# A change to a kernel

A Trainium2 kernel in Tile. Each change is traced through the code before it is run; then its result is given, and at the end why.

## The inputs

From the reference program:

~~~python
D_MODEL = 1024
BATCH = 1
SEQ = 256
DEPTH = 1
MLA_HEADS = 8
MLA_Q_LORA = 384
MLA_KV_LORA = 256
MLA_DN = 64
MLA_DR = 32
MLA_DV = 64
ROPE_THETA = 10000.0
Q_BLOCK = 128
SSM_HEADS = 16
SSM_HEAD_DIM = 64
SSM_D_INNER = SSM_HEADS * SSM_HEAD_DIM
SSM_GROUPS = 4
SSM_STATE = 64
SSM_CONV = 5
SSM_CHUNK = 128
SSM_CONV_DIM = SSM_D_INNER + 2 * SSM_GROUPS * SSM_STATE
CNV_CH = 512
CNV_WIDTH = 31
N_EXPERTS = 32
TOP_K = 4
D_FF = 1024
SWIGLU_LIMIT = 7.0
SWIGLU_ALPHA = 1.702
MOE_BLOCK = 128
DN_ALPHA = (2 * DEPTH) ** 0.25
DN_BETA = (8 * DEPTH) ** -0.25
IN_SIZES = (MLA_Q_LORA, MLA_KV_LORA, MLA_DR,
            SSM_D_INNER, SSM_CONV_DIM, 2 * SSM_HEADS,
            CNV_CH, CNV_CH,
            3 * D_MODEL)
N_IN = sum(IN_SIZES)
kernel_name = "hybrid_mla_ssd_conformer_moe_deepnorm"
~~~

The reference program's inputs, by name, type and shape:

~~~text
x: float32 [1, 256, 1024]
w_in: float32 [1, 1024, 7360]
b_in: float32 [1, 7360]
mla_q_norm: float32 [1, 384]
mla_kv_norm: float32 [1, 256]
mla_w_uq: float32 [1, 384, 768]
mla_w_ukv: float32 [1, 256, 1024]
w_br_attn: float32 [1, 512, 1024]
ssm_conv_w: float32 [1, 5, 1536]
ssm_conv_b: float32 [1, 1536]
ssm_dt_bias: float32 [1, 2, 16]
ssm_a_log: float32 [1, 2, 16]
ssm_d: float32 [1, 16]
ssm_norm: float32 [1, 1024]
w_br_ssm: float32 [1, 1024, 1024]
cnv_dw_w: float32 [1, 31, 512]
cnv_dw_b: float32 [1, 512]
cnv_ln_g: float32 [1, 512]
cnv_ln_b: float32 [1, 512]
w_br_conv: float32 [1, 512, 1024]
b_br_conv: float32 [1, 1024]
w_out: float32 [1, 1024, 1024]
ln1_g: float32 [1, 1024]
ln1_b: float32 [1, 1024]
router_w: float32 [1, 1024, 32]
router_b: float32 [1, 32]
moe_w_gate_up: float32 [1, 32, 1024, 2048]
moe_b_gate_up: float32 [1, 32, 2048]
moe_w_down: float32 [1, 32, 1024, 1024]
moe_b_down: float32 [1, 32, 1024]
ln2_g: float32 [1, 1024]
ln2_b: float32 [1, 1024]
~~~

## The kernel

This version passes the check below. Parts that the changes do not touch are left out, as marked.

~~~python
from contextlib import ExitStack
import numpy as np
import concourse.bass as bass
import concourse.tile as tile
from concourse import mybir
from concourse._compat import with_exitstack
F32 = mybir.dt.float32
F32R = mybir.dt.float32r
I32 = mybir.dt.int32
U32 = mybir.dt.uint32
AF = mybir.ActivationFunctionType
ALU = mybir.AluOpType
AX = mybir.AxisListType
PSUM = bass.MemoryType.PSUM
P = 128
D = 1024
S = 256
KT = D // P
HEADS = 8
DN, DR, DV = 64, 32, 64
QL, KVL = 384, 256
G = 4
NE = 32
FF = 1024
CAP = 64
TINY = 32
TOP = CAP + TINY
SL = 2 * TOP
LIMIT = 7.0
SIG_ALPHA = 1.702
DN_ALPHA = 2.0 ** 0.25
RSQRT_SEED = float(0x5F3759DF)
SCALE = (DN + DR) ** -0.5
UB = 8
NAHEAD = 4
NR = (11, 12, 14, 18, 19)
SLOTS = (9, 10, *range(9), *range(11, NR[4]))
XK = 2
LOW_POOL = tuple(u for u in range(3, 82) if u % 3 or u > 60 and u % 2)
MANUAL = {mybir.EngineType.PE}
OFF = dict(cq=0, ckv=384, kr=640, z=672, xbc=1696, dt=3232, a=3264, g=3776,
           ga=4288, gs=5312, gc=6336)
def _swap(c):
    return np.concatenate([c[16:32], c[0:16]])
SEQ = """
# ... lines 46 to 54 left out
ORDER = [(w.rstrip("0123456789"), int(w[len(w.rstrip("0123456789")):])) for w in SEQ.split()]
N_MIX = ORDER.index(("end", 0))
# ... lines 57 to 59 left out
    def proj(off):
        cols = off + r(P) if np.isscalar(off) else off
        for kt in range(KT):
            blocks.append(("w_in", kt * P, cols))
# ... lines 64 to 108 left out
BLOCKS, B_MIX = _plan()
NU = -(-len(BLOCKS) // UB)
VEC = {}
def _vec_plan():
    n = 0
    for name, w in (("b_g", 4), ("b_z", 8), ("b_gc", 8), ("b_ga", 8), ("b_gs", 8), ("cw5", 60), ("cb5", 12),
                    ("cw31", 128), ("clg", 4), ("clb", 4),
                    ("b_a", 4), ("b_xbc", 12), ("b_cq", 3), ("b_ckv", 2), ("b_kr", 1), ("cb31", 4),
                    ("qn", 3), ("kvn", 2), ("sn", 8), ("sd", 8), ("bbc", 8), ("lng", 8), ("lnb", 8)):
        VEC[name] = (n, w)
        n += w
    return n
NV = _vec_plan()
CST = {}
# ... lines 123 to 125 left out
    def add(name, a, part=0):
        a = np.asarray(a, np.float32)
        CST[name] = (part, n[part], a.shape[1])
        n[part] += a.shape[1]
        cols[part].append(a)
# ... lines 131 to 139 left out
    pos = np.arange(S, dtype=np.float32)
# ... lines 141 to 148 left out
    slot = np.stack([p % CAP, p % TINY, p % TINY + CAP, p + TOP, p + TOP + P], 1) + 1
# ... lines 150 to 153 left out
def tile_trunk(ctx, tc, xT_d, xn_d, wf_d, vec_d, row_d, rw_d, cst_d, cst2_d, rope_d, ln1_d, ln2_d,
               bgu_d, bdn_d, wgu_d, wdn_d, out_d):
    nc = tc.nc
    V, A, T, PO = nc.vector, nc.scalar, nc.tensor, nc.gpsimd
    p0 = ctx.enter_context(tc.tile_pool(name="p0", bufs=1))
    psums = ExitStack()
    psp = psums.enter_context(tc.tile_pool(name="psp", bufs=1, space=PSUM))
    def mm(name, shape=None):
        return psp.tile(shape or [P, 512], F32, tag="mm", name=name, bufs=4)
    def sm(name, shape=None):
        return psp.tile(shape or [P, 512], F32, tag="sm", name=name, bufs=4)
    cst = [p0.tile(list(CONSTS.shape), F32, name="cst"), None]
    def C(name, a=0, b=None):
        i, o, w = CST[name]
        return cst[i][:, o + a:o + (w if b is None else b)]
    def W(name, i):
        o, _ = VEC[name]
        return vec[:, o + i:o + i + 1]
    def WR(name):
        o, w = VEC[name]
        return vec[:, o:o + w]
    rings = {}
    def slot(n, name, shape, dt=F32):
        return rings[n].tile(shape, dt, tag=f"r{n}", name=name, bufs=1)
    def open_ring(name, lo, hi):
        pool = ctx.enter_context(tc.tile_pool(name=name, bufs=1, side="right", reuse_waits="tile"))
        rings.update({n: pool for n in range(lo, hi)})
    open_ring("ring", 0, NR[0])
    wps, frs, xhs, mix, early = [ExitStack() for _ in range(5)]
    wp = wps.enter_context(tc.tile_pool(name="wp", bufs=1))
    fr = frs.enter_context(tc.tile_pool(name="fr", bufs=1))
    fx = xhs.enter_context(tc.tile_pool(name="fx", bufs=1))
    m1 = mix.enter_context(tc.tile_pool(name="m1", bufs=1, side="right"))
    m0 = early.enter_context(tc.tile_pool(name="m0", bufs=1, side="right"))
    vec = wp.tile([P, NV], F32, name="vec")
    xraw = slot(0, "xraw", [P, KT, S])
    xh = fx.tile([P, KT, S], F32R, name="xh")
    xl = fx.tile([P, KT, S], F32R, name="xl")
    last = {}
# ... lines 193 to 195 left out
    def unit(u):
        if u not in units:
            raw = wp.tile([P, UB, P], F32, tag="raw", name=f"raw{u}", bufs=3)
            last["sp"] = nc.sync.dma_start(raw, wf_d[u].rearrange("p (b n) -> p b n", n=P))
            h = wp.tile([P, UB, P], F32R, tag="wh", name=f"wh{u}", bufs=3)
            l = wp.tile([P, UB, P], F32R, tag="wl", name=f"wl{u}", bufs=3)
# ... lines 202 to 212 left out
    def nxt(n=1):
        b = state["b"]
        state["b"] = b + n
        h, l = unit(b // UB)
        i = b % UB
        assert i + n <= UB
        if n == 1:
            return h[:, i], l[:, i]
        return (h[:, i:i + n].rearrange("p b n -> p (b n)"),
                l[:, i:i + n].rearrange("p b n -> p (b n)"))
# ... lines 223 to 230 left out
    cst[1] = m1.tile(list(CONSTS2.shape), F32, name="cst2")
    row = wp.tile([P, 3 * NE], F32, name="row")
    nc.sync.dma_start(row, row_d)
    def ln_tiles(pool, name):
        return [(pool.tile([P, 5], F32, name=f"{name}mv{c}"), pool.tile([P, 2, 6], F32, name=f"{name}st{c}"))
                for c in range(2)]
# ... lines 237 to 240 left out
    def acc3(ps, nk, mh, ml):
        for k in range(nk):
            wh, wl = nxt()
            T.matmul(ps, wh, mh(k), start=(k == 0), stop=False)
            T.matmul(ps, wh, ml(k), start=False, stop=False)
            T.matmul(ps, wl, mh(k), start=False, stop=(k == nk - 1))
    def rsqrt(r, v, t):
        V.tensor_scalar(r.bitcast(I32), v.bitcast(I32), -0.5, RSQRT_SEED, op0=ALU.mult, op1=ALU.add)
        for _ in range(3):
            V.tensor_mul(t, r, v)
            V.scalar_tensor_tensor(t, t, -0.5, r, op0=ALU.mult, op1=ALU.mult)
            V.scalar_tensor_tensor(r, t, 1.5, r, op0=ALU.add, op1=ALU.mult)
    def proj(name):
        ps = mm(name, [P, S])
        acc3(ps, KT, lambda k: xh[:, k], lambda k: xl[:, k])
        return ps
    def split(dst_h, dst_l, src):
        A.copy(dst_h, src)
        last["dve"] = V.tensor_sub(dst_l, src, dst_h.bitcast(F32))
    nh = sum(VEC["clb"])
    V.tensor_scalar_mul(vec[:, 0:nh], vec[:, 0:nh], 0.5)
    cvh = fr.tile([P, 4, S], F32R, name="cvh")
    cvl = fr.tile([P, 4, S], F32R, name="cvl")
    ssh = fr.tile([P, 8, S], F32R, name="ssh")
    ssl = fr.tile([P, 8, S], F32R, name="ssl")
    oth = fr.tile([P, 4, S], F32R, name="oth")
    otl = fr.tile([P, 4, S], F32R, name="otl")
    def tmp(name, shape=None, tag="t1", bufs=4, dt=F32, pool=None):
        return (pool or m1).tile(shape or [P, S], dt, tag=tag, name=name, bufs=bufs)
    UW, RW = S + 31, S + 28
# ... lines 271 to 279 left out
    xps = [m0.tile([P, S + 4], F32, name=f"xp{c}") for c in range(3)]
# ... lines 281 to 289 left out
    cq = m0.tile([P, 5, S], F32, name="cq")
    cqh = m0.tile([P, 5, S], F32R, name="cqh")
    cql = m0.tile([P, 5, S], F32R, name="cql")
    nc.sync.dma_start(tab, rope_d)
    dtv = m1.tile([P, 2, NE], F32, name="dtv")
    av = m1.tile([P, 2, NE], F32, name="av")
    rr = m1.tile([P, 2, NE], F32, name="rr")
    csT = m1.tile([64, S], F32R, name="csT")
    selr = m1.tile([P, NE], F32R, name="selr")
    def colsum(name, t):
        ps = sm(name, [P, 2])
        for c in range(2):
            T.matmul(ps[:, c:c + 1], t[:, c * P:(c + 1) * P], C("ones", 0, 1), start=True, stop=True)
        return ps
    def fold(name, src):
        t = tmp(name)
        V.tensor_reduce(t, src.rearrange("p c n -> p n c"), axis=AX.X, op=ALU.add)
        return t
    def spread(name, col):
        ps = sm(name, [P, S])
        for c in range(2):
            T.matmul(ps[:, c * P:(c + 1) * P], col[:, c:c + 1].to_broadcast([P, P]), C("ident"),
                     start=True, stop=True)
        return ps
    def rstd(name, ps, n, eps):
        w = m1.tile([P, 3, 2], F32, tag="rst", name=name + "w", bufs=4)
        V.tensor_scalar(w[:, 0], ps, 1.0 / n, eps, op0=ALU.mult, op1=ALU.add)
        rsqrt(w[:, 1], w[:, 0], w[:, 2])
        return w[:, 1]
    def do_cnv(c):
        pa = proj(f"pa{c}")
        at = tmp(f"cav{c}")
        A.activation(at, pa, AF.Identity, bias=W("b_a", c), scale=1.0)
# ... lines 323 to 325 left out
        A.activation(th, pg, AF.Tanh, bias=W("b_g", c), scale=0.5)
# ... lines 327 to 338 left out
        py = sm(f"cvy{c}", [P, S])
# ... lines 340 to 349 left out
        acc = tmp(f"xacc{t}", tag="xacc", bufs=3, pool=m0)
# ... lines 351 to 355 left out
        dst = xs[:, t] if t < 8 else bmat[:, t - 8] if t < 10 else cmat[:, t - 10]
        V.scalar_tensor_tensor(dst, th, 1.0, acc, op0=ALU.add, op1=ALU.mult)
    def do_dt(_):
        sc = m0
# ... lines 360 to 363 left out
        dtr = sc.tile([P, 2, NE], F32, name="dtr")
        V.tensor_tensor(dtr, pdt, dtb.unsqueeze(1).to_broadcast([P, 2, NE]), op=ALU.add)
        ee = sc.tile([P, 2, NE], F32, name="ee")
        A.activation(ee, dtr, AF.Abs)
        A.activation(ee, ee, AF.Exp, scale=-1.0)
        sv = sc.tile([P, 2, NE], F32, name="sv")
# ... lines 370 to 372 left out
        zz = sc.tile([P, 2, NE], F32, name="zz")
        V.tensor_mul(zz, sv, sv)
        qq = sc.tile([P, 2, NE], F32, name="qq")
# ... lines 376 to 378 left out
        V.scalar_tensor_tensor(qq, qq, 1.0, sv, op0=ALU.add, op1=ALU.mult)
        V.tensor_scalar(dtr, dtr, 0.0, 0.5, op0=ALU.max, op1=ALU.mult)
        V.tensor_add(dtv, dtr, qq)
        V.tensor_scalar_mul(dtv, dtv, 2.0)
        na = sc.tile([P, NE], F32, name="na")
# ... lines 384 to 389 left out
        for c in range(2):
# ... lines 391 to 397 left out
            r2 = sc.tile([P, 2, NE], F32, name=f"r2{c}")
# ... lines 399 to 407 left out
    def do_cq(t):
        pc = proj(f"pc{t}")
        A.activation(cq[:, t], pc, AF.Identity, bias=W("b_cq", t) if t < 3 else W("b_ckv", t - 3), scale=1.0)
    def do_kr(_):
        pk = proj("pkr")
        kro = tmp("kro")
        V.scalar_tensor_tensor(kro[0:64], pk[0:64], W("b_kr", 0)[0:64], tab[0:64], op0=ALU.add, op1=ALU.mult)
        A.activation(kro[64:96], pk[64:96], AF.Identity, bias=W("b_kr", 0)[64:96], scale=1.0)
        dts.append(kro)
        yield
        pkk = sm("pkk", [P, S])
        T.matmul(pkk, C("addm")[0:64], kro[0:64], start=True, stop=True)
        A.copy(krr, pkk)
# ... lines 421 to 429 left out
        for (lo, n, gn), r in zip(parts, rs):
# ... lines 431 to 433 left out
    def do_z(t):
        pz = proj(f"pz{t}")
        if not szs:
            szs.append(slot(8, "sz", [P, 8, S]))
        sz = szs[0]
        th = tmp(f"zth{t}")
        A.activation(th, pz, AF.Tanh, bias=W("b_z", t), scale=0.5)
        zv = tmp(f"zv{t}")
        A.activation(zv, pz, AF.Identity, bias=W("b_z", t), scale=0.5)
        V.scalar_tensor_tensor(sz[:, t], th, 1.0, zv, op0=ALU.add, op1=ALU.mult)
    def do_v(_):
        pv = [mm(f"pv{c}") for c in range(2)]
        for k in range(2):
            wh, wl = nxt(4)
            for c in range(2):
                lh = cqh[:, 3 + k, c * P:(c + 1) * P]
                ll = cql[:, 3 + k, c * P:(c + 1) * P]
                T.matmul(pv[c], lh, wh, start=(k == 0), stop=False)
                T.matmul(pv[c], lh, wl, start=False, stop=False)
                T.matmul(pv[c], ll, wh, start=False, stop=(k == 1))
        for c in range(2):
            A.copy(vt[:, c], pv[c])
    def do_qk(j):
        for i in range(2):
            pq = mm(f"pq{j}{i}", [P, S])
            acc3(pq, 3, lambda k: cqh[:, k], lambda k: cql[:, k])
            n_, r_ = (slice(0, 64), slice(64, 128)) if i == 0 else (slice(64, 128), slice(0, 64))
            A.copy(qts[n_, j, i], pq[n_])
            V.tensor_mul(qts[r_, j, i], pq[r_], tab[r_])
            A.copy(kts[r_, j, i], krr[r_])
        pkn = mm(f"pkn{j}", [P, S])
        acc3(pkn, 2, lambda k: cqh[:, 3 + k], lambda k: cql[:, 3 + k])
        A.copy(kts[0:64, j, 0], pkn[0:64])
        A.copy(kts[64:128, j, 1], pkn[64:128])
# ... lines 468 to 506 left out
    def do_mid(_):
        early.close()
        m2s.append(mix.enter_context(tc.tile_pool(name="m2", bufs=1, side="right", reuse_waits="tile")))
# ... lines 510 to 558 left out
        py = sm(f"py{g}", [P, 2, S])
# ... lines 560 to 589 left out
    def do_conf(_):
# ... lines 591 to 593 left out
        w = m1.tile([P, 2], F32, name="cvm")
# ... lines 595 to 597 left out
        V.tensor_tensor(cacc, cacc, rm.unsqueeze(1).to_broadcast([P, 4, S]), op=ALU.subtract)
# ... lines 599 to 605 left out
        V.tensor_tensor(cacc, cacc, r.unsqueeze(1).to_broadcast([P, 4, S]), op=ALU.mult)
# ... lines 607 to 613 left out
    def do_g(d):
        for key in ("gc", "ga", "gs"):
            pg = proj(f"pg_{key}{d}")
            th = fr.tile([P, S], F32, tag="gth", name=f"th_{key}{d}", bufs=3 * NAHEAD)
            A.activation(th, pg, AF.Tanh, bias=W("b_" + key, d), scale=0.5)
            if key == "gc":
                PO.tensor_scalar_add(th, th, 1.0)
            gths[(key, d)] = th
            yield
# ... lines 623 to 643 left out
    pre = {}
    def ring_tile(name, n=None):
        if n is None:
            n = nload[0]
            nload[0] += 1
        return slot(SLOTS[n % NR[4]], f"ew{n}_{name}", [P, 2048])
    def do_pre(n):
        e, u = divmod(n, 12)
        assert n == nload[0]
        t, src = ring_tile(f"{e}_{u}"), rows_of(e, u)
        extra.extend([lambda a=a: nc.sync.dma_start(t[:, a:a + 1024], src[:, a:a + 1024]) for a in (0, 1024)])
        pre[(e, u)] = shaped(t, u)
    def rows_of(e, u):
        return wgu_v[e, u] if u < 8 else wdn_v[e, (u - 8) // 2, u % 2]
    def shaped(t, u):
        return t if u < 8 else t.rearrange("p (k n) -> p k n", k=2)
    def load(e, u, n=None, eng=nc.sync):
        if (e, u) in pre:
            return pre.pop((e, u))
        t = ring_tile(f"{e}_{u}", n)
        eng.dma_start(t, rows_of(e, u))
        return shaped(t, u)
    nx, m2s, ys, dts, gths, att, mx, late, szs = [0], [], [], [], {}, {}, [], {}, []
    steps = dict(cnv=do_cnv, x=do_x, dt=do_dt, cq=do_cq, kr=do_kr, cqn=do_cqn, z=do_z, v=do_v, qk=do_qk,
                 att=do_att, mid=do_mid, ssd=do_ssd, nrm=do_norm, conf=do_conf, g=do_g, pre=do_pre, br=do_br)
    live = {}
    def advance(kind, i):
        if (kind, i) in live:
            next(live[kind, i], None)
        else:
            live[kind, i] = steps[kind](i) or iter(())
            next(live[kind, i], None)
# ... lines 676 to 679 left out
    lnp = ctx.enter_context(tc.tile_pool(name="lnp", bufs=1, side="right"))
    rw = lnp.tile([P, KT, NE], F32, name="rw")
    bgu_t = lnp.tile([P, 1024], F32R, name="bgu_t")
    bdn_t = lnp.tile([P, 512], F32R, name="bdn_t")
    rcs = lnp.tile([P, 2, NE], F32, name="rcs")
    lnr = lnp.tile([16, P], F32, name="lnr")
    lgb = lnp.tile([P, 2, KT], F32, name="lgb")
    V.tensor_copy(lgb.rearrange("p i k -> p (i k)"), vec[:, VEC["lng"][0]:VEC["lng"][0] + 2 * KT])
    def hi_lo(name):
        return [lnp.tile([P, 2048], F32R, tag="hl" + x, name=name + x, bufs=1) for x in "hl"]
# ... lines 690 to 697 left out
    def biases():
        for t_, d_, n in ((bgu_t, bgu_d, 1024), (bdn_t, bdn_d, 512)):
            b_ = wp.tile([P, UB, P], F32, tag="raw", name=f"bst{n}", bufs=3).rearrange("p b n -> p (b n)")[:, 0:n]
            nc.sync.dma_start(b_, d_)
            A.copy(t_, b_)
            V.tensor_sub(t_[64:128], b_[64:128], t_[64:128].bitcast(F32))
    def router_weights():
        w2 = fr.tile([P, S], F32, tag="gth", name="rwb", bufs=3 * NAHEAD).rearrange("p (k e) -> p k e", k=KT)
        V.tensor_tensor(w2, rw, lgb[:, 1].unsqueeze(2).to_broadcast([P, KT, NE]), op=ALU.mult)
        V.tensor_reduce(rcs[:, 1], w2.rearrange("p k e -> p e k"), axis=AX.X, op=ALU.add)
        V.tensor_tensor(rw, rw, lgb[:, 0].unsqueeze(2).to_broadcast([P, KT, NE]), op=ALU.mult)
        V.tensor_reduce(rcs[:, 0], rw.rearrange("p k e -> p e k"), axis=AX.X, op=ALU.add)
        ps = sm("prcs", [P, 2, NE])
        T.matmul(ps, C("ones"), rcs, start=True, stop=True)
        V.tensor_copy(rcs, ps)
        V.tensor_add(rcs[:, 1], rcs[:, 1], row[:, 2 * NE:3 * NE])
# ... lines 714 to 725 left out
    xp_ = ctx.enter_context(tc.tile_pool(name="xnp", bufs=1, side="right", reuse_waits="tile"))
    xn = xp_.tile([P, 2, D], F32, name="xn")
# ... lines 728 to 731 left out
    held = []
    def out(group, c, ns):
        for kk, wh, wl in group:
            for i, (st, mv) in enumerate(((mxh, wh), (mxh, wl), (mxl, wh))):
                for n in ns:
                    T.matmul(pw[c][n], st[:, kk, c * P:(c + 1) * P], mv[:, n * 512:(n + 1) * 512],
                             start=(kk == 0 and i == 0), stop=(kk == 7 and i == 2))
# ... lines 739 to 750 left out
    def ln_steps(mv, st):
        r, v, t = mv[:, 3:4], mv[:, 1:2], mv[:, 2:3]
        steps = [lambda: V.bn_aggr(mv[:, 0:2], st), lambda: V.tensor_scalar_add(v, v, 1e-5),
                 lambda: V.tensor_scalar(r.bitcast(I32), v.bitcast(I32), -0.5, RSQRT_SEED,
                                         op0=ALU.mult, op1=ALU.add)]
        for _ in range(3):
            steps += [lambda: V.tensor_mul(t, r, v),
                      lambda: V.scalar_tensor_tensor(t, t, -0.5, r, op0=ALU.mult, op1=ALU.mult),
                      lambda: V.scalar_tensor_tensor(r, t, 1.5, r, op0=ALU.add, op1=ALU.mult)]
        return steps
    def zip_run(*lists):
        for i in range(max(map(len, lists))):
            for l in lists:
                if i < len(l):
                    l[i]()
# ... lines 766 to 773 left out
    mo = ctx.enter_context(tc.tile_pool(name="mo", bufs=1, reuse_waits="tile"))
    nh_, nl_ = [t.rearrange("p (c n) -> p c n", c=2) for t in hi_lo("n")]
    acc = xn
    x1t = [mo.tile([P, KT, SL], F32, tag="xg", name=f"x1t{c}", bufs=2)[:, :, 0:P] for c in range(2)]
    blt = mo.tile([P, NE, 2], F32R, name="blt")
    Gm = [mo.tile([P, NE], F32, name=f"Gm{c}") for c in range(2)]
    rank = [mo.tile([P, NE], F32, name=f"rank{c}") for c in range(2)]
    rankT = mo.tile([P, S], F32R, name="rankT")
    cnt = mo.tile([P, NE + 1], I32, name="cnt")
    size = mo.tile([P, NE], I32, name="size")
    base = mo.tile([P, NE], F32, name="base")
    idr = mo.tile([P, P], F32R, name="idr")
    ohp = [mo.tile([P, 2, SL], F32R, tag="ohp", name="ohp0", bufs=2)]
    chain = ExitStack()
    ch = chain.enter_context(tc.tile_pool(name="ch", bufs=1, reuse_waits="tile"))
    pl, prk = [None, None], [None, None]
    Pm = [ch.tile([P, NE], F32, name=f"Pm{c}") for c in range(2)]
    eq = [ch.tile([P, 4, NE], F32, name=f"eq{c}") for c in range(2)]
    v8 = [ch.tile([P, 8], F32, name=f"v8{c}") for c in range(2)]
    ge = [ch.tile([P, 4], F32, name=f"ge{c}") for c in range(2)]
    gs = [ch.tile([P, 2], F32, name=f"gs{c}") for c in range(2)]
    nrm = None
    def residual(c, n):
        ns = slice(n * 512, (n + 1) * 512)
        V.scalar_tensor_tensor(xn[:, c, ns], pw[c][n], 0.5, xn[:, c, ns], op0=ALU.mult, op1=ALU.add)
    def bns(c, n):
        V.bn_stats(lnv[c][1][:, n], xn[:, c, n * 512:(n + 1) * 512])
    def ln_row(i):
        pb = bank(i, f"lnr{i}", [P, 4, P])
        for k in range(4):
            r = i * 4 + k
            T.matmul(pb[:, k], C("ident")[0:16, r:r + 1].to_broadcast([16, P]), lnr, start=True, stop=True)
        return pb.rearrange("p a b -> p (a b)")
    def turn(c):
        for hf in range(2):
            ptp = mm(f"x1tp{c}{hf}", [P, 4, P])
            for k in range(4):
                kk = hf * 4 + k
                T.transpose(ptp[:, k], xn[:, c, kk * P:(kk + 1) * P], C("ident"))
            A.copy(x1t[c][:, hf * 4:hf * 4 + 4], ptp)
    def raw_logits(c, ks=range(KT)):
        if pl[c] is None:
            pl[c] = sm(f"plg{c}", [P, NE])
        for k in ks:
            T.matmul(pl[c], x1t[c][:, k], rw[:, k], start=(k == 0), stop=(k == KT - 1))
    def norm(c):
        mv = lnv[c][0]
        V.scalar_tensor_tensor(mv[:, 4:5], mv[:, 0:1], -1.0, mv[:, 3:4], op0=ALU.mult, op1=ALU.mult)
        A.activation(nrm[c], xn[:, c], AF.Identity, bias=mv[:, 4:5], scale=mv[:, 3:4])
    def low(c, n, eng):
        h = slice(n * 512, (n + 1) * 512)
        eng.tensor_tensor(nl_[:, c, h], nrm[c][:, h], nh_[:, c, h].bitcast(F32), op=ALU.subtract)
    def choose(c):
        lg = ch.tile([P, NE], F32, tag="lg", name=f"lg{c}", bufs=1)
        i8 = ch.tile([P, 8], U32, name=f"i8{c}")
        f8 = ch.tile([P, 8], F32, name=f"f8{c}")
        mv = lnv[c][0]
        return [
            lambda: V.scalar_tensor_tensor(lg, pl[c], mv[:, 3:4], rcs[:, 1], op0=ALU.mult, op1=ALU.add),
            lambda: V.scalar_tensor_tensor(lg, rcs[:, 0], mv[:, 4:5], lg, op0=ALU.mult, op1=ALU.add),
            lambda: V.max(v8[c], lg),
            lambda: V.max_index(i8, v8[c], lg),
            lambda: V.tensor_copy(f8, i8),
            lambda: V.tensor_tensor(eq[c], C("iota_e").unsqueeze(1).to_broadcast([P, 4, NE]),
                                    f8[:, 0:4].unsqueeze(2).to_broadcast([P, 4, NE]), op=ALU.is_equal),
            lambda: V.tensor_reduce(Pm[c], eq[c].rearrange("p k e -> p e k"), axis=AX.X, op=ALU.add)]
    def ranks(c):
        if c == 0:
            prk[0] = sm("prk0", [P, NE])
        T.matmul(prk[c], C("uf"), Pm[c], start=(c == 0), stop=True)
        if c == 0:
            prk[1] = sm("prk1", [P, NE])
            T.matmul(prk[1], C("ones"), Pm[0], start=True, stop=False)
    def exps(c):
        A.mul(gs[c][:, 0:1], v8[c][:, 0:1], -1.0)
        A.activation(ge[c], v8[c][:, 0:4], AF.Exp, bias=gs[c][:, 0:1], scale=1.0, accum_out=gs[c][:, 1:2])
    def gates(c):
        gq = eq[c]
        V.reciprocal(gs[c][:, 1:2], gs[c][:, 1:2])
        V.tensor_scalar_mul(ge[c], ge[c], gs[c][:, 1:2])
        V.tensor_tensor(gq, eq[c], ge[c].unsqueeze(2).to_broadcast([P, 4, NE]), op=ALU.mult)
        V.tensor_reduce(Gm[c], gq.rearrange("p k e -> p e k"), axis=AX.X, op=ALU.add)
    def onehot(dst, c, e0):
        V.tensor_tensor(dst[:, c, 0:P].rearrange("p (r s) -> p r s", r=2),
                        C("iota_s", 0, CAP).unsqueeze(1).to_broadcast([P, 2, CAP]),
                        rank[c][:, e0:e0 + 2].unsqueeze(2).to_broadcast([P, 2, CAP]), op=ALU.is_equal)
    def onehot_small(dst, c, e):
        V.tensor_scalar(small(dst, c, e), C("iota_s", 0, TINY), base[:, e:e + 1], rank[c][:, e:e + 1],
                        op0=ALU.add, op1=ALU.is_equal)
    def wide(t, c, e):
        return t[:, c, (e % 2) * CAP:(e % 2 + 1) * CAP]
    def small(t, c, e):
        return t[:, c, P + (e % 2) * TINY:P + (e % 2 + 1) * TINY]
    def gather(dst, oh, k0, name):
        n = oh.shape[-1]
        pt = sm(f"pgx{name}{k0}", [P, 2, n])
        for k in (k0, k0 + 1):
            for c in range(2):
                for i, src in enumerate((nh_, nl_)):
                    T.matmul(pt[:, k - k0], src[:, c, k * P:(k + 1) * P], oh[:, c],
                             start=(c == 0 and i == 0), stop=(c == 1 and i == 1))
        for k in (k0, k0 + 1):
            xcopy(dst(k), pt[:, k - k0], k, k // 2 % 2)
    def xcopy(dst, src, k, vector=False):
        if vector:
            V.tensor_scalar(dst, src, lgb[:, 0, k:k + 1], lgb[:, 1, k:k + 1], op0=ALU.mult, op1=ALU.add)
        else:
            A.activation(dst, src, AF.Identity, scale=lgb[:, 0, k:k + 1], bias=lgb[:, 1, k:k + 1])
    def gather_first(c, hf):
        for k in range(4):
            kk = 4 * hf + k
            T.matmul(pgd[hf][:, k], nrm[c][:, kk * P:(kk + 1) * P], ohp[0][:, c, 0:P].bitcast(F32),
                     start=(c == 0 and k == 0), stop=(c == 1 and k == 3))
    def sizes(e):
        return [nc.values_load(size[0:1, e:e + 1], engines=g, min_val=0, max_val=2,
                               skip_runtime_bounds_check_because="a sum of two comparisons of a count")
                for g in ((ENG.PE,), (ENG.Activation, ENG.DVE), (ENG.PE, ENG.Activation, ENG.DVE))]
    def more_columns(e, both, pg, rows):
        with tc.If(both > 1):
            for k in range(KT):
                for c in range(2):
                    for i, src in enumerate(rows):
                        oh = small(ohp[0], c, e)
                        l = src[c][:, k * P:(k + 1) * P]
                        T.matmul(pg[:, k], l, oh.bitcast(F32) if len(rows) == 1 else oh,
                                 start=(c == 0 and i == 0), stop=(c == 1 and i == len(rows) - 1))
            for k in range(KT):
                xcopy(small(xg0, k, e), pg[:, k], k)
    def bias_lhs(e):
        bl = mo.tile([P, 2, CAP], F32R, tag="bl", name=f"bl{e}", bufs=2)
        V.tensor_copy(bl, blt[:, e].bitcast(F32).unsqueeze(2).to_broadcast([P, 2, CAP]))
        return bl.rearrange("p a b -> p (a b)")
    ENG = mybir.EngineType
    PO.memset(rankT.bitcast(F32), 0.0)
    with tc.manual_schedule():
        def part(c, n):
            out(held, c, (n,))
        def stats(c, n):
            residual(c, n)
            bns(c, n)
# ... lines 914 to 927 left out
        lnt = ch.tile([P, 2, D], F32, name="lnt")
        nrm = [ch.tile([P, D], F32, name=f"nrm{c}") for c in range(2)]
# ... lines 930 to 952 left out
        V.tensor_scalar(base, pn, float(CAP), float(CAP), op0=ALU.is_gt, op1=ALU.mult)
        few = ch.tile([P, NE], F32, tag="lg", name="few", bufs=1)
        V.tensor_scalar(few, pn, float(TINY), None, op0=ALU.is_gt)
        V.scalar_tensor_tensor(size, pn, float(CAP), few, op0=ALU.is_gt, op1=ALU.add)
# ... lines 957 to 959 left out
        xg0 = mo.tile([P, KT, SL], F32, tag="xg", name="xg0", bufs=2)
# ... lines 961 to 979 left out
        cmx = ch.tile([P, 1], F32, name="cmx")
# ... lines 981 to 993 left out
    ex = ctx.enter_context(tc.tile_pool(name="ex", bufs=1, reuse_waits="tile"))
    psums.close()
    pse = ctx.enter_context(tc.tile_pool(name="pse", bufs=1, space=PSUM, reuse_waits="tile"))
    def bank(i, name, shape=None):
        return pse.tile(shape or [P, 512], F32, tag=f"g{i}", name=name, bufs=1)
    def sm(name, shape=None):
        return pse.tile(shape or [P, 512], F32, tag="sm", name=name, bufs=2)
    def quarter(w, h, q):
        return w.rearrange("p (g n) -> p g n", g=2)[:, :, h * 512 + q * 256:h * 512 + (q + 1) * 256]
    def gate_tiles(name):
        return [ex.tile([P, 256], F32, tag=t, name=f"{t}{name}", bufs=b) for t, b in (("gv", 2), ("sg", 2), ("uv", 3))]
    def swiglu_into(tiles, ps):
        gv, sg, uv = tiles
        V.tensor_scalar_min(gv, ps[:, 0:256], LIMIT)
        A.activation(sg, gv, AF.Tanh, scale=0.5 * SIG_ALPHA)
        V.tensor_scalar(uv, ps[:, 256:512], LIMIT, -LIMIT, op0=ALU.min, op1=ALU.max)
        V.scalar_tensor_tensor(gv, sg, 1.0, gv, op0=ALU.add, op1=ALU.mult)
        V.scalar_tensor_tensor(uv, uv, 1.0, gv, op0=ALU.add, op1=ALU.mult)
    def gate_mm(pgs, lhs, e):
        for c in range(2):
            l = lhs(c).bitcast(F32)
            n = l.shape[-1]
            for h in range(P // n):
                T.matmul(pgs[h * n:(h + 1) * n], l, Gm[c][:, e:e + 1], start=(c == 0), stop=(c == 1))
    def slots(sc, pbr, slot_, e):
        if slot_ == 1:
            V.tensor_scalar(sc, pbr[:, 0:S], base[:, e:e + 1], C("slot", 1, 2), op0=ALU.subtract, op1=ALU.is_equal)
        else:
            V.tensor_scalar(sc, pbr[:, 0:S], C("slot", slot_, slot_ + 1), None, op0=ALU.is_equal)
    def swiglu(ps, name):
        gv = ex.tile([P, 256], F32, tag="gv", name=f"gv{name}", bufs=2)
        V.tensor_scalar_min(gv, ps[:, 0:256], LIMIT)
        sg = ex.tile([P, 256], F32, tag="sg", name=f"sg{name}", bufs=2)
        A.activation(sg, gv, AF.Tanh, scale=0.5 * SIG_ALPHA)
        uv = ex.tile([P, 256], F32, tag="uv", name=f"uv{name}", bufs=3)
        V.tensor_scalar(uv, ps[:, 256:512], LIMIT, -LIMIT, op0=ALU.min, op1=ALU.max)
        V.scalar_tensor_tensor(gv, sg, 1.0, gv, op0=ALU.add, op1=ALU.mult)
        V.scalar_tensor_tensor(uv, uv, 1.0, gv, op0=ALU.add, op1=ALU.mult)
        return uv
    def alternate(uv, j):
        return uv.rearrange("t (p j) -> t j p", j=2)[:, j]
    def turned(uv, name, pT=None):
        if pT is None:
            pT = sm(f"pT{name}", [P, 2, P])
        for j in range(2):
            T.transpose(pT[:, j], alternate(uv, j), C("ident"))
        hT = ex.tile([P, 2, P], F32, tag="hT", name=f"hT{name}", bufs=4)
        A.activation(hT, pT, AF.Copy, scale=0.5)
        return hT
    def gate_slots(lhs, e, name):
        pgs = sm(f"pgs{name}", [P, 1])
        for c in range(2):
            l = lhs(c).bitcast(F32)
            n = l.shape[-1]
            for h in range(P // n):
                T.matmul(pgs[h * n:(h + 1) * n], l, Gm[c][:, e:e + 1], start=(c == 0), stop=(c == 1))
        gsl = ex.tile([P, 2], F32, tag="gsl", name=f"gsl{name}", bufs=4)[:, 0:1]
        V.tensor_copy(gsl, pgs)
        return gsl
    def scatter_lhs(e, slot_, sc, name):
        pbr = sm(f"pbr{name}", [P, S])
        T.matmul(pbr, idr[:, e:e + 1].to_broadcast([P, P]), rankT, start=True, stop=True)
        slots(sc, pbr, slot_, e)
    def weigh(pY, gsl, yh, yl):
        A.activation(yh, pY, AF.Copy, scale=gsl)
        V.scalar_tensor_tensor(yl, pY, gsl, yh.bitcast(F32), op0=ALU.mult, op1=ALU.subtract)
    def scatter(pos, c, sc, ys, start=True):
        for i, y in enumerate(ys):
            for n in range(2):
                r = slice(n * 64, (n + 1) * 64)
                T.matmul(pos[n], sc[r, c * P:(c + 1) * P], y[r], start=(start and i == 0), stop=(i == 1))
    def add(c, n, po):
        dst = acc[:, c, n * 512:(n + 1) * 512]
        V.tensor_add(dst, dst, po)
    def flush(prev, cs=(0, 1)):
        if prev:
            e, sc, yh, yl = prev
            for c in cs:
                pos = [sm(f"pos{e}{c}{n}") for n in range(2)]
                scatter(pos, c, sc, (yh, yl))
                for n in range(2):
                    add(c, n, pos[n])
    def grp(t, g):
        return t[g * TINY:(g + 1) * TINY]
    def hint(e):
        if e == LATE - 1:
            tc.mark_branch_hint_location("overflow", hint="LikelyTaken",
                                         engines=(ENG.PE, ENG.Activation, ENG.DVE))
    def expert(e, oh, xg, bl, wt, prev, cur, fill):
        pe, da, both = first if e == 0 else sizes(e)
        lo = (e % 2) * CAP
        s_ = slice(lo, lo + CAP)
        x_ = slice(P + (e % 2) * TINY, P + (e % 2 + 1) * TINY)
        _, sc, yh, yl = cur
        if e == 1:
            more_columns(e, both, bank(5, f"pgs{e}", [P, KT, TINY]), ([nh_[:, c] for c in range(2)], [nl_[:, c] for c in range(2)]))
        pL = [bank(2 + q, f"pGL{e}{q}") for q in range(2)]
        pS = bank(4, f"pGS{e}")
        def up_many(k0):
            if k0 == 0:
                for q in range(2):
                    T.matmul(pL[q], bl, bgu_t[:, q * 512:(q + 1) * 512], start=True, stop=False)
            for k in (k0, k0 + 1):
                for q in range(2):
                    for h in range(2):
                        T.matmul(pL[q][h * 64:(h + 1) * 64].rearrange("p (g n) -> p g n", g=2),
                                 xg[:, k, s_], quarter(wt[k], h, q), start=False, stop=(k == KT - 1))
        def up_four(k0):
            if k0 == 0:
                for g, (h, q) in enumerate(QUARTERS):
                    T.matmul(grp(pS, g), bl[:, g * TINY:(g + 1) * TINY].bitcast(F32),
                             bgu_t[:, q * 512:(q + 1) * 512].bitcast(F32), start=True, stop=False)
            for k in (k0, k0 + 1):
                for g, (h, q) in enumerate(QUARTERS):
                    T.matmul(grp(pS, g).rearrange("p (g n) -> p g n", g=2), xg[:, k, x_],
                             quarter(wt[k], h, q), start=False, stop=(k == KT - 1))
        for k0 in range(0, KT, 2):
            with tc.If(pe > 0):
                up_many(k0)
            with tc.If(pe != 1):
                up_four(k0)
            if k0 <= 2:
                flush(prev, (k0 // 2,))
            elif k0 == 4:
                aux = bank(5, f"aux{e}", [P, S + 2])
                T.matmul(aux[:, 0:S], idr[:, e:e + 1].to_broadcast([P, P]), rankT, start=True, stop=True)
                gate_mm(aux[:, S:S + 1], lambda c: wide(oh, c, e), e)
                gate_mm(aux[:, S + 1:S + 2], lambda c: small(oh, c, e), e)
                gsl = ex.tile([P, 2], F32, tag="gsl", name=f"gsl{e}", bufs=4)
                V.tensor_copy(gsl, aux[:, S:S + 2])
        uv = [gate_tiles(f"{e}_{q}") for q in range(2)]
        with tc.If(da > 0):
            for q in range(2):
                swiglu_into(uv[q], pL[q])
        uv.append(gate_tiles(f"{e}_2"))
        with tc.If(da != 1):
            swiglu_into(uv[2], pS)
        fill()
        pY = [bank(i, f"pY{e}{i}") for i in range(2)]
        pTL = bank(2, f"pTL{e}", [P, 2, 2, P])
        pTS = bank(4, f"pTS{e}", [P, 2, P])
        hT = [ex.tile([P, 2, P], F32, tag="hT", name=f"hT{e}{i}", bufs=4) for i in range(3)]
        with tc.If(both > 0):
            hint(e)
            T.matmul(pY[0], bl, bdn_t, start=True, stop=False)
            for q in range(2):
                for j in range(2):
                    T.transpose(pTL[:, q, j], alternate(uv[q][2], j), C("ident"))
                A.activation(hT[q], pTL[:, q], AF.Copy, scale=0.5)
            slots(sc, aux, 0, e)
            for b in range(2):
                for h in range(2):
                    for j in range(2):
                        for n in range(2):
                            T.matmul(pY[0][n * 64:(n + 1) * 64], hT[b][:, j, h * CAP:(h + 1) * CAP],
                                     wt[KT + 2 * b + h][:, j, n * 512:(n + 1) * 512],
                                     start=False, stop=(b == 1 and h == 1 and j == 1))
            weigh(pY[0], gsl[:, 0:1], yh, yl)
        with tc.If(both > 1):
            for c in range(2):
                pos = [sm(f"pom{e}{n}") if c == 0 else bank(2 + n, f"pom{e}{n}") for n in range(2)]
                scatter(pos, c, sc, (yh, yl))
                for n in range(2):
                    add(c, n, pos[n])
        with tc.If(both != 1):
            hint(e)
            for n in range(2):
                T.matmul(grp(pY[1], 2 * n), bl[:, n * CAP:n * CAP + TINY].bitcast(F32), bdn_t.bitcast(F32),
                         start=True, stop=False)
            for j in range(2):
                T.transpose(pTS[:, j], alternate(uv[2][2], j), C("ident"))
            A.activation(hT[2], pTS, AF.Copy, scale=0.5)
            for b in range(2):
                for h in range(2):
                    down_quarter(pY[1], hT[2], wt[KT + 2 * b + h], b, h)
            slots(sc, aux, 1, e)
            weigh(pY[1], gsl[:, 1:2], yh, yl)
    QUARTERS = [(h, q) for h in range(2) for q in range(2)]
    def down_quarter(pY, hT, w, b, h):
        g = 2 * h + b
        for j in range(2):
            for n in range(2):
                T.matmul(grp(pY, 2 * n + j), hT[:, j, g * TINY:(g + 1) * TINY],
                         w[:, j, n * 512:(n + 1) * 512],
                         start=(j == 1 and (b, h) == (0, 0)), stop=((b, h) == (1, 1)))
    def pe_order():
        return tc.manual_schedule(engines={mybir.EngineType.PE})
    def heavy_onehot(e, part):
        oh = ex.tile([P, 2, P], F32R, tag="sg", name=f"ohx{e}h{part}", bufs=2)
        for c in range(2):
            V.tensor_scalar(oh[:, c], C("iota_s"), rank[c][:, e:e + 1], -float(TOP + part * P),
                            op0=ALU.subtract, op1=ALU.is_equal)
        return oh
    def heavy_gather(e, part, ohx):
        nm = f"{e}h{part}"
        rows = [ex.tile([P, 2, P], F32, tag=("gv", "uv")[i % 2], name=f"xgx{nm}{i}", bufs=2 + i % 2) for i in range(4)]
        for k0 in range(0, KT, 2):
            gather(lambda k: rows[k // 2][:, k % 2], ohx, k0, nm)
        return rows
    def heavy(e, part, wt, cur):
        nm = f"{e}h{part}"
        ohx = heavy_onehot(e, part)
# ... lines 1196 to 1201 left out
        for k in range(KT):
            for h, q in qs:
                T.matmul(ps[h, q].rearrange("p (g n) -> p g n", g=2), xgx[k // 2][:, k % 2], quarter(wt[k], h, q),
                         start=False, stop=(k == KT - 1))
        gsl = gate_slots(lambda c: ohx[:, c], e, nm)
        _, sc, yh, yl = cur
        scatter_lhs(e, 3 + part, sc, nm)
        hT = {hq: turned(swiglu(ps[hq], f"{nm}_{hq[0]}{hq[1]}"), f"{nm}_{hq[0]}{hq[1]}") for hq in qs}
        for n in range(2):
            pY = bank(n, f"pY{nm}{n}")
            T.matmul(pY, bls[n], bdn_t, start=True, stop=False)
            for b in range(2):
                for h in range(2):
                    for j in range(2):
                        T.matmul(pY, hT[h, b][:, j], wt[KT + 2 * b + h][:, j, n * 512:(n + 1) * 512],
                                 start=False, stop=(b == 1 and h == 1 and j == 1))
            weigh(pY, gsl, yh, yl)
            for c in range(2):
                po = sm(f"pos{nm}{c}{n}")
                for i, y in enumerate((yh, yl)):
                    T.matmul(po, sc[:, c * P:(c + 1) * P], y, start=(i == 0), stop=(i == 1))
                add(c, n, po)
    parked = (ex.tile([P, S], F32R, name="sc"), ex.tile([P, 512], F32R, name="yh"),
              ex.tile([P, 512], F32R, name="yl"))
    ALL = (ENG.PE, ENG.Activation, ENG.DVE, ENG.Pool)
    def count(e, engines):
        return nc.values_load(cnt[P - 1:P, e:e + 1], engines=engines, min_val=0, max_val=S,
                              skip_runtime_bounds_check_because="a count of the 256 tokens")
    LATE = NE - 4
    def columns(dst, e0):
        with tc.issue_after(last["ch"].ins):
            for c in range(2):
                onehot(dst, c, e0)
                for i in range(2):
                    onehot_small(dst, c, e0 + i)
    ohn, xgn, nbl = ohp[0], xg0, bl0
    prev = None
    for e in range(NE):
        more = e // 2 + 1 < NE // 2
        if e % 2 == 0:
            oh, xg = ohn, xgn
            if more:
                ohn = mo.tile([P, 2, SL], F32R, tag="ohp", name=f"ohp{e + 2}", bufs=2)
                xgn = mo.tile([P, KT, SL], F32, tag="xg", name=f"xg{e + 2}", bufs=2)
                columns(ohn, e + 2)
        def fill(e=e, more=more):
            if more:
                for k0 in (0, 2) if e % 2 == 0 else (4, 6):
                    gather(lambda k: xgn[:, k], ohn, k0, str(e))
        wt = [load(e, u) for u in range(12)]
        bl = nbl
        if e + 1 < NE:
            nbl = bias_lhs(e + 1)
        if e == LATE:
            flush(prev)
            prev = None
            free = [nload[0] + i for i in range(4)]
            with tc.If(count(NE, ALL) > TOP, label="overflow"):
                for x in range(NE):
                    with tc.If(count(x, ALL) > TOP):
                        for part in range(2):
                            heavy(x, part, [load(x, u, free[u % 4], PO) for u in range(12)], (f"{x}x", *parked))
        cur = (e, *parked)
        with pe_order():
            expert(e, oh, xg, bl, wt, prev, cur, fill)
        prev = cur
    with tc.manual_schedule():
        mv2 = ex.tile([P, 2, 5], F32, name="mv2")
        st2 = ex.tile([P, 2, 2, 6], F32, name="st2")
        _, sc, yh, yl = prev
        pz = [[None, None], [None, None]]
        def total(c):
            for n in range(2):
                pz[c][n] = bank(4 + n, f"pz{c}{n}") if c else sm(f"pz{c}{n}")
                if c == 0:
                    T.matmul(pz[c][n], C("ident"), acc[:, c, n * 512:(n + 1) * 512], start=True, stop=False)
            scatter(pz[c], c, sc, (yh, yl), start=(c == 1))
        def add1(n):
            dst = acc[:, 1, n * 512:(n + 1) * 512]
            V.tensor_add(dst, dst, pz[1][n])
            pz[1][n] = dst
        def bns2(c, n):
            V.bn_stats(st2[:, c, n], pz[c][n])
        def finish(c):
            yo, mv = acc[:, c], mv2[:, c]
            mean, rs = mv[:, 0:1], mv[:, 3:4]
            lo, hi = slice(0, 512), slice(512, D)
            def scaled(n, q):
                A.activation(yo[:, q], pz[c][n], AF.Identity, bias=mv[:, 4:5], scale=rs)
                V.tensor_tensor(yo[:, q], yo[:, q], lg[n], op=ALU.mult)
            def low1():
                if c:
                    V.scalar_tensor_tensor(yo[:, lo], yo[:, lo], mean, lg[0], op0=ALU.subtract, op1=ALU.mult)
                else:
                    scaled(0, lo)
            def high():
                scaled(1, hi)
                for i in range(2):
                    q = slice(512 + i * 256, 768 + i * 256)
                    PO.tensor_tensor(yo[:, q], yo[:, q], lb[i], op=ALU.add)
            def low2():
                if c:
                    V.scalar_tensor_tensor(yo[:, lo], yo[:, lo], rs, lg[2], op0=ALU.mult, op1=ALU.add)
                else:
                    V.tensor_tensor(yo[:, lo], yo[:, lo], lg[2], op=ALU.add)
            def store():
                for q in (lo, hi):
                    nc.sync.dma_start(out_d[c * P:(c + 1) * P, q], yo[:, q])
            return low1, high, low2, store
        total(0)
        total(1)
        lg = [ln_row(i) for i in range(4)]
        lb = [ex.tile([P, 256], F32, tag="hT", name=f"lb{i}", bufs=4) for i in range(2)]
        for i in range(2):
            A.copy(lb[i], lg[3][:, i * 256:(i + 1) * 256])
        bns2(0, 0)
        bns2(0, 1)
        add1(0)
        add1(1)
        V.bn_aggr(mv2[:, 0, 0:2], st2[:, 0])
        bns2(1, 0)
        bns2(1, 1)
# ... lines 1324 to 1331 left out
_INS = ["xT", "xn", "wf", "vec", "row", "rw", "cst", "cst2", "rope", "ln1", "ln2", "bgu", "bdn", "wgu", "wdn"]
_OUT = (1, S, D)
def pack(inputs):
# ... lines 1335 to 1343 left out
    def put(name, a):
        o, w = VEC[name]
        vec[:, o:o + w] = a
    def cols(a):
        return a.reshape(-1, P).T
# ... lines 1349 to 1353 left out
    put("b_kr", np.concatenate([kr, _swap(kr), np.tile(b[OFF["dt"]:OFF["dt"] + NE], 2)])[:, None])
# ... lines 1355 to 1373 left out
    arrays = {
        "xT": kp(x.T), "xn": x, "wf": wf,
        "vec": vec, "row": np.tile(row[None], (P, 1)), "rw": kp(f["router_w"][0]),
# ... lines 1377 to 1383 left out
def kernel(**inputs):
# ... lines 1385 to 1389 left out
    for name in _INS:
        a = packed[name]
        arrays[f"in_{name}_dram"] = a
        args.append(nc.dram_tensor(f"in_{name}_dram", a.shape, mybir.dt.from_np(a.dtype), kind="ExternalInput").ap())
    args.append(nc.dram_tensor("out_0_dram", (S, D), F32, kind="ExternalOutput").ap())
# ... lines 1395 to 1399 left out
~~~

## The check

Each version is built for the chip and then run in the instruction-level simulator with its race detector on. The run must end, and the outputs must be finite and agree with the reference within bounds. A version can fail by a data race, a semaphore race, a deadlock, NaN or inf, wrong values, a read of memory that it has not written, or a refusal by the build. The simulator fills memory that was never written with NaN and refuses most reads of bytes that still belong to an earlier tile. Tile gives a tile its slot at its first write; tiles of one tag take their slots in the order in which the code first writes them, while other ready work may be reordered; a deadlock over slots is found when the kernel is built.

## Change 1, to the kernel above

~~~diff
--- before.py
+++ after.py
@@ -799,11 +799,11 @@
     def bns(c, n):
         V.bn_stats(lnv[c][1][:, n], xn[:, c, n * 512:(n + 1) * 512])
     def ln_row(i):
-        pb = bank(i, f"lnr{i}", [P, 4, P])
+        pb = sm(f"lnr{i}", [P, 4, P])
         for k in range(4):
             r = i * 4 + k
             T.matmul(pb[:, k], C("ident")[0:16, r:r + 1].to_broadcast([16, P]), lnr, start=True, stop=True)
-        return pb.rearrange("p a b -> p (a b)")
+        A.copy(lnrows[0][:, i * 512:(i + 1) * 512], pb.rearrange("p a b -> p (a b)"))
     def turn(c):
         for hf in range(2):
             ptp = mm(f"x1tp{c}{hf}", [P, 4, P])
@@ -1057,11 +1057,11 @@
     def weigh(pY, gsl, yh, yl):
         A.activation(yh, pY, AF.Copy, scale=gsl)
         V.scalar_tensor_tensor(yl, pY, gsl, yh.bitcast(F32), op0=ALU.mult, op1=ALU.subtract)
-    def scatter(pos, c, sc, ys, start=True):
+    def scatter(pos, c, sc, ys, start=True, last=True):
         for i, y in enumerate(ys):
             for n in range(2):
                 r = slice(n * 64, (n + 1) * 64)
-                T.matmul(pos[n], sc[r, c * P:(c + 1) * P], y[r], start=(start and i == 0), stop=(i == 1))
+                T.matmul(pos[n], sc[r, c * P:(c + 1) * P], y[r], start=(start and i == 0), stop=(last and i == 1))
     def add(c, n, po):
         dst = acc[:, c, n * 512:(n + 1) * 512]
         V.tensor_add(dst, dst, po)
@@ -1129,6 +1129,10 @@
         with tc.If(da != 1):
             swiglu_into(uv[2], pS)
         fill()
+        if e == NE - 1:
+            keep(0, 0)
+            keep(0, 1)
+            keep(1, 0)
         pY = [bank(i, f"pY{e}{i}") for i in range(2)]
         pTL = bank(2, f"pTL{e}", [P, 2, 2, P])
         pTS = bank(4, f"pTS{e}", [P, 2, P])
@@ -1149,8 +1153,13 @@
                                      wt[KT + 2 * b + h][:, j, n * 512:(n + 1) * 512],
                                      start=False, stop=(b == 1 and h == 1 and j == 1))
             weigh(pY[0], gsl[:, 0:1], yh, yl)
+        if e == NE - 1:
+            keep(1, 1)
         with tc.If(both > 1):
             for c in range(2):
+                if e == NE - 1:
+                    scatter(pz[c], c, sc, (yh, yl), start=False, last=False)
+                    continue
                 pos = [sm(f"pom{e}{n}") if c == 0 else bank(2 + n, f"pom{e}{n}") for n in range(2)]
                 scatter(pos, c, sc, (yh, yl))
                 for n in range(2):
@@ -1228,6 +1237,10 @@
         return nc.values_load(cnt[P - 1:P, e:e + 1], engines=engines, min_val=0, max_val=S,
                               skip_runtime_bounds_check_because="a count of the 256 tokens")
     LATE = NE - 4
+    lnrows, pz = [], [[None, None], [None, None]]
+    def keep(c, n):
+        pz[c][n] = bank(3 - n, f"pz{c}{n}") if c else sm(f"pz{c}{n}")
+        T.matmul(pz[c][n], C("ident"), acc[:, c, n * 512:(n + 1) * 512], start=True, stop=False)
     def columns(dst, e0):
         with tc.issue_after(last["ch"].ins):
             for c in range(2):
@@ -1248,6 +1261,10 @@
             if more:
                 for k0 in (0, 2) if e % 2 == 0 else (4, 6):
                     gather(lambda k: xgn[:, k], ohn, k0, str(e))
+            if e == NE - 3:
+                lnrows.append(ring_tile("ln"))
+                for i in range(4):
+                    ln_row(i)
         wt = [load(e, u) for u in range(12)]
         bl = nbl
         if e + 1 < NE:
@@ -1269,17 +1286,6 @@
         mv2 = ex.tile([P, 2, 5], F32, name="mv2")
         st2 = ex.tile([P, 2, 2, 6], F32, name="st2")
         _, sc, yh, yl = prev
-        pz = [[None, None], [None, None]]
-        def total(c):
-            for n in range(2):
-                pz[c][n] = bank(4 + n, f"pz{c}{n}") if c else sm(f"pz{c}{n}")
-                if c == 0:
-                    T.matmul(pz[c][n], C("ident"), acc[:, c, n * 512:(n + 1) * 512], start=True, stop=False)
-            scatter(pz[c], c, sc, (yh, yl), start=(c == 1))
-        def add1(n):
-            dst = acc[:, 1, n * 512:(n + 1) * 512]
-            V.tensor_add(dst, dst, pz[1][n])
-            pz[1][n] = dst
         def bns2(c, n):
             V.bn_stats(st2[:, c, n], pz[c][n])
         def finish(c):
@@ -1291,7 +1297,7 @@
                 V.tensor_tensor(yo[:, q], yo[:, q], lg[n], op=ALU.mult)
             def low1():
                 if c:
-                    V.scalar_tensor_tensor(yo[:, lo], yo[:, lo], mean, lg[0], op0=ALU.subtract, op1=ALU.mult)
+                    V.scalar_tensor_tensor(yo[:, lo], pz[c][0], mean, lg[0], op0=ALU.subtract, op1=ALU.mult)
                 else:
                     scaled(0, lo)
             def high():
@@ -1308,16 +1314,12 @@
                 for q in (lo, hi):
                     nc.sync.dma_start(out_d[c * P:(c + 1) * P, q], yo[:, q])
             return low1, high, low2, store
-        total(0)
-        total(1)
-        lg = [ln_row(i) for i in range(4)]
-        lb = [ex.tile([P, 256], F32, tag="hT", name=f"lb{i}", bufs=4) for i in range(2)]
-        for i in range(2):
-            A.copy(lb[i], lg[3][:, i * 256:(i + 1) * 256])
+        lg = [lnrows[0][:, i * 512:(i + 1) * 512] for i in range(4)]
+        lb = [lg[3][:, i * 256:(i + 1) * 256] for i in range(2)]
+        for c in range(2):
+            scatter(pz[c], c, sc, (yh, yl), start=False)
         bns2(0, 0)
         bns2(0, 1)
-        add1(0)
-        add1(1)
         V.bn_aggr(mv2[:, 0, 0:2], st2[:, 0])
         bns2(1, 0)
         bns2(1, 1)
~~~

### Trace

1. Hunks in order.
 - `ln_row`: PSUM tile moves from tag `g{i}` to tag `sm`; the result is copied by ScalarE into `lnrows[0]`, columns i*512 to (i+1)*512; no return value.
 - `scatter`: new argument `last`, which gates `stop`.
 - `expert`, after `fill()`: for e = 31, `keep(0,0)`, `keep(0,1)`, `keep(1,0)`.
 - `expert`, after the `both > 0` block: `keep(1,1)`; inside `both > 1`, e = 31 scatters into `pz[c]` instead of `pom` tiles.
 - New names `lnrows`, `keep`; `pz` moves up from the tail; banks `sm`, `sm`, `g3`, `g2`.
 - `fill`: at e = 29, `lnrows.append(ring_tile("ln"))` and four `ln_row` calls; touches `nload` and one ring tag.
 - Tail: `total`, `add1`, the `lb` copies and their tiles go; `low1` reads `pz[c][0]`; `lg` and `lb` become slices of `lnrows[0]`; two closing scatters with `start=False`.

2. `ln_row`: is the copy legal, and are the names bound? The tile is `[P, 4, P]` fp32, 2 KiB, one bank. `A.copy` reads PSUM and writes SBUF, which ScalarE may do. The target is `[P, 2048]`, and i = 0..3 covers 0..2047 exactly. `lnrows` is a later local of the same function, filled before the calls at e = 29. The `sm` seen at that time is the two-buffer one. The four tiles rotate over two slots, each freed by its own copy. `lnr` lives in `lnp`, a pool entered on `ctx`. This closes.

3. `scatter(..., last=True)`: does the argument hide the dictionary `last`? Inside `scatter` only the boolean is used; `columns` uses `last["ch"]` in its own scope. Closed.

4. `keep` at e = 31: is `acc` complete, and are the banks free? `flush(prev, ...)` runs at k0 = 0 and 2 and adds expert 30 into both halves of `acc` before `fill()`, so `keep` reads the sum through expert 30. The `sm` tag then holds pz00 and pz01 in both slots. Later uses of `sm` in the printed code of this pass: `pom` is skipped for e = 31 by `continue`, and `fill` does no gather because 31 // 2 + 1 = 16 is not below 16. None remains among the printed lines.
 `bank(3 - n)`: n = 0 gives g3, whose former tile `pL[1]` is last read in the `da > 0` block before `fill()`. n = 1 gives g2, whose order is `pL[0]`, `pTL`, pz11; `keep(1,1)` follows the transposes and copies of `pTL`. The PE order is the code order, and each wait is on earlier ScalarE or VectorE work. No cycle here.

5. Does the accumulation hold? Each `keep` matmul has `start=True` over a whole bank and all 128 partitions; every later scatter has `start=False`, so it adds where the bits are set, as the Trainium skill says of PSUM. With both = 2, the wide scatter goes into `pz` before the `both != 1` block rewrites `sc`, `yh` and `yl`, and the tail scatter adds the small part. With both = 0 or 1 only the tail scatter adds. The n = 0 and n = 1 row halves go to different banks. Expert 31 is counted once per part; sums agree with the removed `total` and `add1`.

6. `low1` with c = 1: `pz[1][0]` in PSUM, `lg[0]` in SBUF, one PSUM tensor input, legal for VectorE. `high` runs on GpSimd with `lb[i]`, now SBUF slices of the ln tile, which it may read. The removed `add1` waits are replaced by reads of `pz` after the scatters. Closed.

7. The ring tile: which slot does "ln" get, and how long is it held? `ring_tile` with n None takes `n = nload[0]` and increments it, and returns `slot(SLOTS[n % NR[4]], ...)`. `NR[4]` is 19; `SLOTS` has 2 + 9 + 8 = 19 distinct entries, and each tag `r{n}` has `bufs=1`.
 Each (e, u) consumes one number, whether by `do_pre` or by `load`; the overflow loads pass `n` explicitly and do not count. Before expert 29's `fill`, experts 0..29 have taken 30 * 12 = 360 numbers, 0..359, on the printed calls. So "ln" takes n = 360, 360 % 19 = 18, `SLOTS[18]` = 18, tag `r18`.
 Expert 30 then loads n = 361..372 and expert 31 n = 373..384. The next number with residue 18 is 379, which is expert 31, u = 379 - 373 = 6.

8. Can n = 379 take tag `r18` while "ln" still holds it? "ln" is first written by `ln_row`'s copy at e = 29, before expert 31's loads are written in code. Its last readers are the tail: `lg` in `low1`, `scaled` and `low2`, and `lb` in `high`. The slot comes free only when all accessors of "ln" are done. So the DMA `eng.dma_start(t, rows_of(31, 6))` must wait for the tail.

9. Can the tail's reads go ahead of that load? `low1` for c = 1 reads `pz[1][0]`, and `scaled` for c = 0 reads `pz[0][n]`; both follow the closing `scatter(pz[c], ...)` with expert 31's `yh` and `yl`. Those come from `weigh(pY...)`, from `hT`, from `pL` and `pS`, whose last products are `quarter(wt[k], h, q)` with k = 6 and 7 at k0 = 6. `wt[6]` is ew379. The chain is: load of ew379 waits for release of "ln"; release waits for the tail reads; the tail waits for expert 31; expert 31 waits for ew379. It closes on itself.

10. Could the unseen lines shift the count and avoid it? If other calls had moved `nload`, "ln" would have some n0, and the 24 following numbers n0 + 1 to n0 + 24 would still include n0 + 19, with the same tag, as the seventh load of expert 31. The pool has one buffer per tag, so no second slot exists. Prefetching cannot move expert 31's loads earlier, since `do_pre` asserts `n == nload[0]` and starts from expert 0. The finding does not rest on the offset.

11. Weighing: bank reuse, accumulation, operand legality and names in steps 2 to 6 all close. The slot cycle in steps 7 to 10 is certain on every schedule, because one-buffer tag `r18` is needed by expert 31's u = 6 while "ln" must survive until after that expert. A deadlock over slots is found when the kernel is built, before any value is produced. The forecast is a deadlock.

Verdict before the run: it deadlocks (chance of passing: 4 in 100).

### Result

The version deadlocked.

~~~text
DeadlockException: Deadlock detected!
Tile ew379_31_6_27267 (needed by I-27268, InstDMACopy from kernel.py::664) is waiting for a slot of tag 'r18' of pool 'ring4' (bufs=1); all of that tag's slots are held by ew360_ln_26897.
If the tiles on a line above must be live at the same time, raise bufs= for their tag or give some of them another tag.
  line 1397, in kernel: with tile.TileContext(nc) as tc:
~~~

## Trying a fix

Steps 7 to 10 found this: ew360_ln holds r18, the one-buffer tag that ew379_31_6 needs. A repair must leave fewer than 19 ring numbers after ln. Taking it in expert 30's fill leaves only expert 31's twelve loads.

~~~diff
--- before.py
+++ after.py
@@ -1262,5 +1262,5 @@
                 for k0 in (0, 2) if e % 2 == 0 else (4, 6):
                     gather(lambda k: xgn[:, k], ohn, k0, str(e))
-            if e == NE - 3:
+            if e == NE - 2:
                 lnrows.append(ring_tile("ln"))
                 for i in range(4):
~~~

On the printed count ln becomes n = 372, tag r11, after expert 29's n = 353 in that slot; expert 31 takes 373 to 384, and the next claimant, 391, never comes. Each `sm` tile of `ln_row` is still freed by its copy before expert 30's `pom` tiles. What remains is a second fault in the `keep` accumulation or the left-out tail lines, hidden because the build stopped first; steps 4 to 6 make that less likely than a pass. Chance of passing: 84 in 100.

The patched version passed the check.

The run confirms that the shorter count after "ln" ends the slot cycle; it was not run on a chip, and no run tested the `keep` hunks alone. The patch cures the fault for the check and keeps the whole change, with `ln_row` one expert later. By the same count, expert 31's `fill` (n = 384 with "ln" taken last, 384 % 19 = 4) is another place; it was not run. "A repair must leave fewer than 19 ring numbers" is too strong: a tile outside the ring would also end this cycle, if SBUF has room for it.

## Why change 1 failed

The rule that decides the case is one buffer per tag, held until all accessors are done; the one buffer is `bufs=1` in `slot`, the message names "ln" as its holder, and the release after all accessors is Tile's. Before the change the printed lines of the tail read no ring tile: `ln_row` returned PSUM banks, and `lb` lay in `ex`, so no ring load waited for a reader in those lines.

On a chip. The build stops while the instructions are being ordered, so no program exists and nothing reaches a chip.

The trace in hindsight. The forecast was right. Steps 7 to 9 decided it, and recounted they agree with the message. The result settles the doubt of step 10, whether left-out calls shift the count: they do not, since the message gives "ln" the number that step 7 counted. Steps 4 to 6, on bank reuse and accumulation in `pz`, were not run for the failing version, because the build stopped first; the patched version keeps `keep` and the closing scatters and passed.

To carry over. When a change takes an extra tile from a ring of single-buffer tags and reads it late, count the ring's numbers forward to the next tile with the same residue and check whether the late readers depend on that tile's load.
